# A change to a kernel

A Trainium2 kernel in Tile. Each change is traced through the code before it is run; then its result is given, and at the end why.

## The inputs

From the reference program:

~~~python
D_MODEL = 1024
BATCH = 1
SEQ = 512
DEPTH = 2
CTX_LEN = 256
GRID_W = 64
Q_BLOCK = 128
ROPE_THETA = 10000.0
EPS = 1e-6
F_GROUPS = 4
F_GROUP_DIM = 128
F_WIDTH = F_GROUPS * F_GROUP_DIM
MLA_HEADS = 8
MLA_Q_RANK = 256
MLA_KV_RANK = 256
MLA_NOPE_DIM = 64
MLA_ROPE_DIM = 32
MLA_QK_DIM = MLA_NOPE_DIM + MLA_ROPE_DIM
MLA_V_DIM = 64
MLA_WIDTH = MLA_HEADS * MLA_V_DIM
GQA_HEADS = 8
GQA_KV_HEADS = 2
GQA_GROUP = GQA_HEADS // GQA_KV_HEADS
GQA_HEAD_DIM = 64
GQA_WIDTH = GQA_HEADS * GQA_HEAD_DIM
GQA_KV_WIDTH = GQA_KV_HEADS * GQA_HEAD_DIM
N_BRANCHES = 3
D_FF = 4 * D_MODEL
N_MOD = 6
KV_COLS = MLA_KV_RANK + MLA_ROPE_DIM + 2 * GQA_KV_WIDTH
KV_SPLITS = (MLA_KV_RANK, MLA_KV_RANK + MLA_ROPE_DIM, MLA_KV_RANK + MLA_ROPE_DIM + GQA_KV_WIDTH)
REST_SPLITS = (F_WIDTH, F_WIDTH + MLA_Q_RANK, F_WIDTH + MLA_Q_RANK + GQA_WIDTH)
IN_COLS = KV_COLS + F_WIDTH + MLA_Q_RANK + GQA_WIDTH + N_BRANCHES * D_MODEL
kernel_name = "hybrid_fourier_mla_gqa_dit_prefix"
def setup_inputs(seed: int = 0) -> dict:
    key = jax.random.key(seed)
    ks = iter(jax.random.split(key, 32))
    def nrm(shape, scale):
        return jax.random.normal(next(ks), shape, jnp.float32) * scale
    def gain(shape):
        return 1.0 + nrm(shape, 0.02)
    L, D = DEPTH, D_MODEL
    beta = (8.0 * DEPTH) ** -0.25
    return {
        "x": nrm((BATCH, SEQ, D), 1.0),
        "c": nrm((BATCH, D), 1.0),
        "ctx": nrm((BATCH, CTX_LEN, D), 1.0),
        "c_ctx": nrm((D,), 1.0),
        "w_ada": nrm((L, D, N_MOD * D), 0.5 * D ** -0.5),
        "b_ada": nrm((L, N_MOD * D), 0.01),
        "w_in": nrm((L, D, IN_COLS), D ** -0.5),
        "b_gate": nrm((L, N_BRANCHES * D), 0.01),
        "mla_q_g": gain((L, MLA_Q_RANK)),
        "mla_kv_g": gain((L, MLA_KV_RANK)),
        "w_uq": nrm((L, MLA_Q_RANK, MLA_HEADS * MLA_QK_DIM), MLA_Q_RANK ** -0.5),
        "w_uk": nrm((L, MLA_KV_RANK, MLA_HEADS * MLA_NOPE_DIM), MLA_KV_RANK ** -0.5),
        "w_uv": nrm((L, MLA_KV_RANK, MLA_HEADS * MLA_V_DIM), MLA_KV_RANK ** -0.5),
        "gqa_q_g": gain((L, GQA_HEAD_DIM)),
        "gqa_k_g": gain((L, GQA_HEAD_DIM)),
        "w_fo": nrm((L, F_WIDTH, D), F_WIDTH ** -0.5),
        "w_mo": nrm((L, MLA_WIDTH, D), MLA_WIDTH ** -0.5),
        "w_go": nrm((L, GQA_WIDTH, D), GQA_WIDTH ** -0.5),
        "w_o": nrm((L, D, D), beta * D ** -0.5),
        "ln1_g": gain((L, D)),
        "ln1_b": nrm((L, D), 0.02),
        "w1": nrm((L, D, D_FF), D ** -0.5),
        "w2": nrm((L, D_FF, D), beta * D_FF ** -0.5),
        "ln2_g": gain((L, D)),
        "ln2_b": nrm((L, D), 0.02),
    }
def setup_inputs(seed=0):
    import zlib
    import numpy as np
    out = dict(_drawn_inputs(seed))
    spreads = {}
    factors = {'ctx': 8.0,
     'c_ctx': 5.103,
     'b_ada': 6.855,
     'b_gate': 8.0,
     'mla_q_g': 8.0,
     'mla_kv_g': 8.0,
     'w_uq': 8.0,
     'w_uk': 8.0,
     'w_uv': 2.696,
     'gqa_q_g': 8.0,
     'gqa_k_g': 8.0,
     'w_go': 2.734}
    for name, (base, spread) in spreads.items():
        noise = np.random.default_rng([zlib.crc32(name.encode()), seed]).standard_normal(out[name].shape)
        drawn = base * np.exp(spread * noise) if base else spread * noise
        out[name] = __import__('jax').numpy.asarray(drawn.astype(out[name].dtype))
    for name, factor in factors.items():
        out[name] = (out[name] * factor).astype(out[name].dtype)
    return out
~~~

## The kernel

This version passes the check below. Parts that the changes do not touch are left out, as marked.

~~~python
import itertools
import math
from contextlib import ExitStack
import numpy as np
import concourse.bass as bass
import concourse.tile as tile
from concourse import mybir
F32 = mybir.dt.float32
F32R = mybir.dt.float32r
AF = mybir.ActivationFunctionType
ALU = mybir.AluOpType
AXX = mybir.AxisListType.X
# ... lines 13 to 15 left out
D = 1024
SEQ = 512
# ... lines 18 to 25 left out
OFF_F, OFF_CQ, OFF_QG, OFF_GATE = 544, 1056, 1312, 1824
NGRP = 8
def shape_tables():
# ... lines 29 to 34 left out
    rows = np.repeat(np.arange(SEQ // 64), 64).astype(np.float32)
# ... lines 36 to 74 left out
class Act:
    def __init__(self, *parts):
        self.parts = [p if isinstance(p, list) else [(0, p.shape[1], p)] for p in parts]
    def at(self, part, k, sl=slice(None)):
        for k0, k1, t in self.parts[part]:
            if k0 <= k < k1:
                return t[:, k - k0, sl]
    def cols(self, part, sl):
        return [(k0, k1, t[:, :, sl]) for k0, k1, t in self.parts[part]]
class Build:
    def __init__(self, tc, A):
        self.tc, self.nc, self.A = tc, tc.nc, A
        self.es = ExitStack()
# ... lines 88 to 90 left out
    def pool(self, es, name, bufs=1, space=None, side=None):
        kw = {}
        if space is not None:
            kw["space"] = space
        if side is not None:
            kw["side"] = side
        if space is not DRAM:
            kw["reuse_waits"] = "tile"
        return es.enter_context(self.tc.tile_pool(name=name, bufs=bufs, **kw))
    def t(self, pool, shape, tag, dt=F32, bufs=None):
        self.n += 1
        kw = {} if bufs is None else {"bufs": bufs}
        return pool.tile(list(shape), dt, tag=tag, name=f"{tag}_{self.n}", **kw)
    def raw(self, pieces, shape):
        r = self.t(self.wp, shape, "raw", bufs=3)
        for sl, v in pieces:
            self.nc.sync.dma_start(r[sl], v)
        return r
    def split(self, src, shape):
        nc = self.nc
        hi = self.t(self.wp, shape, "wh", F32R, bufs=self.NW)
        lo = self.t(self.wp, shape, "wl", F32R, bufs=self.NW)
        nc.scalar.copy(hi, src)
        nc.vector.tensor_sub(lo, src, hi.bitcast(F32))
        return hi, lo
    def split_to(self, hi, lo, src):
        self.nc.scalar.copy(hi, src)
        self.nc.vector.tensor_sub(lo, src, hi.bitcast(F32))
    def chain(self, out, terms):
        n = len(terms)
        for i, (l, r) in enumerate(terms):
            self.nc.tensor.matmul(out, l, r, start=(i == 0), stop=(i == n - 1))
    def bank(self):
        return self.t(self.ps, [128, 512], "one", bufs=4)
    def two(self):
        return self.t(self.ps, [128, 2, 512], "two", bufs=2)
    def w(self, name, l):
        return self.A[name][l].rearrange("(k p) n -> p k n", p=128)
    def unitsA(self, view, c0, nchunk, K=8):
        for g in range(0, nchunk, 2):
            us = [tuple(self.t(self.wp, [128, K, 128], x, F32R, bufs=self.NW) for x in ("wh", "wl")) for _ in range(2)]
            for q in range(2):
                ks = slice(q * K // 2, (q + 1) * K // 2)
                r = self.raw([(slice(None), view[:, ks, c0 + g * 128:c0 + (g + 2) * 128])], [128, K // 2, 256])
                for u in range(2):
# ... lines 136 to 141 stand in the diff
        out = []
        for g in range(0, nk, kper):
            n = min(kper, nk - g)
            pieces = []
            c = 0
            for a, b in colpieces:
                pieces.append(((slice(None), slice(None), slice(c, c + b - a)), view[:, k0 + g:k0 + g + n, a:b]))
                c += b - a
            r = self.raw(pieces, [128, n, ncol])
            hi, lo = self.split(r, [128, n, ncol])
            out += [(hi[:, k], lo[:, k]) for k in range(n)]
        return out
    def termsA(self, unit, act, sl=slice(None), K=8):
        hi, lo = unit
        ts = []
        for k in range(K):
            ts += [(hi[:, k, :], act.at(0, k, sl)), (hi[:, k, :], act.at(1, k, sl)), (lo[:, k, :], act.at(0, k, sl))]
        return ts
    def termsB(self, lh, units, cols=slice(None)):
        ts = []
        for k, (hi, lo) in enumerate(units):
            a, b = lh(k)
            ts += [(a, hi[:, cols]), (a, lo[:, cols]), (b, hi[:, cols])]
        return ts
    def rstd(self, ms, n):
# ... lines 167 to 179 stand in the diff
        return mv[:, 0:1], rs
    def neg_mean(self, mu, rs):
        nb = self.t(self.sm, [128, 1], "nb", bufs=2)
        self.nc.vector.scalar_tensor_tensor(nb, mu, -1.0, rs, op0=ALU.mult, op1=ALU.mult)
        return nb
    def modulate(self, x, pool, cols, act, sl, quick):
        nc = self.nc
        mu, rs = self.ln_stats(x)
        nb = self.neg_mean(mu, rs)
        yield
        xn = self.t(pool, [128, D], "xn", bufs=2)
        nc.scalar.activation(xn, x, AF.Identity, bias=nb, scale=rs)
        yield
        ps = self.two()
# ... lines 194 to 196 left out
        for j in range(8):
            src = ps[:, j // 4, (j % 4) * 128:(j % 4 + 1) * 128]
            if quick and j % 2:
                nc.vector.tensor_scalar(h[:, j], src, cols[:, 0, j:j + 1], cols[:, 1, j:j + 1], op0=ALU.mult, op1=ALU.add)
            else:
                nc.scalar.activation(h[:, j], src, AF.Identity, bias=cols[:, 1, j:j + 1], scale=cols[:, 0, j:j + 1])
        yield
        for (k0, k1, hi), (_, _, lo) in zip(act.cols(0, sl), act.cols(1, sl)):
            if quick and k1 - k0 == 8:
                for a in (0, 4):
                    nc.scalar.copy(hi[:, a:a + 4], h[:, a:a + 4])
                    nc.vector.tensor_sub(lo[:, a:a + 4], h[:, a:a + 4], hi[:, a:a + 4].bitcast(F32))
# ... lines 209 to 215 stand in the diff
            if i < n:
                live.append(start(i))
                i += 1
# ... lines 219 to 224 stand in the diff
        nc.sync.dma_start(cc[:, 0, :], A["c"][0].rearrange("(k p) -> p k", p=128))
        nc.scalar.dma_start(cc[:, 1, :], A["c_ctx"].rearrange("(k p) -> p k", p=128))
        th = self.t(self.sm, [128, 2, 8], "th", bufs=1)
        nc.scalar.activation(th, cc, AF.Tanh, scale=0.5)
        s = self.t(self.sm, [128, 2, 8], "silu", bufs=1)
        nc.vector.scalar_tensor_tensor(s, th, 1.0, cc, op0=ALU.add, op1=ALU.mult)
        nc.vector.tensor_scalar_mul(s, s, 0.5)
        self.s = s
    def mod_start(self, pool):
        nc, A = self.nc, self.A
        view = self.w("w_ada", 0)
        ws = {}
        for g in range(4):
            for q in (0, 3, 1, 2):
                w = ws[q, g] = self.t(pool, [128, 2, 512], "ada", bufs=8)
                nc.sync.dma_start(w, view[:, 2 * g:2 * g + 2, q * 512:(q + 1) * 512])
        acc = [self.t(pool, [128, 512], f"macc{s}", bufs=1) for s in range(2)]
        bc = self.t(pool, [128, 16], "bc")
        nc.scalar.dma_start(bc, A["b_ada"][0, 0:2048].rearrange("(k p) -> p k", p=128))
        ps = [self.bank() for _ in range(3)]
        for g in range(4):
            for q in (0, 3, 1, 2):
                w = ws[q, g]
                for e in range(2):
# ... lines 249 to 252 left out
                    for s in range(2):
                        sc = self.s[:, s, k:k + 1]
                        if k == 0:
                            nc.vector.tensor_scalar_mul(acc[s], w[:, e, :], sc)
                        else:
                            nc.vector.scalar_tensor_tensor(acc[s], w[:, e, :], sc, acc[s], op0=ALU.mult, op1=ALU.add)
        pc = self.bank()
# ... lines 260 to 265 left out
        for s in range(2):
            for j in range(4):
                nc.tensor.matmul(cols[:, s, 12 + j:13 + j], acc[s][:, j * 128:(j + 1) * 128], self.onef, start=True, stop=True)
        for s in range(2):
            dst = self.mc[0][0][s]
            nc.vector.tensor_add(dst[:, 1, :], cols[:, s, 0:8], bc[:, 0:8])
            nc.vector.scalar_tensor_tensor(dst[:, 0, :], cols[:, s, 8:16], 1.0, bc[:, 8:16], op0=ALU.add, op1=ALU.add)
    def mod_chunk(self, l, q, streams, pool):
        nc, A = self.nc, self.A
        view = self.w("w_ada", l)
        acc = [self.t(pool, [128, 512], f"macc{s}", bufs=1) for s in range(streams)]
        b = self.t(pool, [1, 512], "mb", bufs=1)
        nc.sync.dma_start(b, A["b_ada"][l, q * 512:(q + 1) * 512].unsqueeze(0))
        for g in range(4):
            r = self.raw([(slice(None), view[:, 2 * g:2 * g + 2, q * 512:(q + 1) * 512])], [128, 2, 512])
            for k in range(2):
                for s in range(streams):
                    sc = self.s[:, s, 2 * g + k:2 * g + k + 1]
                    if g == 0 and k == 0:
                        nc.vector.tensor_scalar_mul(acc[s], r[:, k, :], sc)
                    else:
                        nc.vector.scalar_tensor_tensor(acc[s], r[:, k, :], sc, acc[s], op0=ALU.mult, op1=ALU.add)
            yield
        hl = [self.split(acc[s], [128, 512]) for s in range(streams)]
        yield
# ... lines 291 to 297 stand in the diff
    def mod_chunks(self, l, qs, pool):
        for q, streams in qs:
            yield from self.mod_chunk(l, q, streams, pool)
    def load_cols(self, l, sub, s):
        nc = self.nc
        o = 3 * sub * D
        dst = self.mc[l][sub][s]
        m = self.mods[l][s]
        nc.sync.dma_start(dst[:, 1, :], m[o:o + D].rearrange("(k p) -> p k", p=128))
        nc.sync.dma_start(dst[:, 0, :], m[o + D:o + 2 * D].rearrange("(k p) -> p k", p=128))
        nc.vector.tensor_scalar_add(dst[:, 0, :], dst[:, 0, :], 1.0)
    def cfg(self, l):
        self.l = l
        if l == 0:
            self.T, self.NB, self.NH, self.NT = TALL, 384, 2, 6
        else:
            self.T, self.NB, self.NH, self.NT = SEQ, 512, 1, 4
        self.TPH = self.NB // 128
    def block(self, shape, dt=F32R, small=False):
        return self.t(self.hbB if small else self.hbA, shape, "hbB" if small else "hbA", dt)
    def where(self, i):
        h, o = divmod(i, self.TPH)
        return h, slice(o * 128, (o + 1) * 128)
    def halves(self):
        return [(h, slice(h * self.NB, (h + 1) * self.NB)) for h in range(self.NH)]
    def tile_list(self):
        return list(range(self.NT)) + ([4, 5] if self.l else [])
    def xrow(self, l, i):
# ... lines 326 to 332 stand in the diff
            fp = self.pool(es, f"f{l}", side="right")
            cd = self.t(fp, [128, 2, 256], "cd", F32R)
            cs = self.t(fp, [128, 2, 2, 4, 258], "cs", F32R)
            if l == 0:
                cc = self.t(fp, [128, 2, 2, 2, 256], "cc", F32R)
            def tables():
                r = self.raw([(slice(None), A["dft_d"])], [128, 256])
                self.split_to(cd[:, 0], cd[:, 1], r)
                for x in range(2):
                    for v in range(2):
                        r = self.raw([(slice(None), A["dft_s"][:, x, 2 * v:2 * v + 2])], [128, 2, 258])
                        self.split_to(cs[:, 0, x, 2 * v:2 * v + 2], cs[:, 1, x, 2 * v:2 * v + 2], r)
                if l == 0:
                    r = self.raw([(slice(None), A["dft_c"])], [128, 2, 2, 256])
                    self.split_to(cc[:, 0], cc[:, 1], r)
            def group(g):
# ... lines 349 to 356 stand in the diff
                yield
                ab = self.block([128, 2, NT, 256], small=True)
                for i in range(0, NT, 2):
                    ps = self.bank().rearrange("p (a b) -> p a b", a=2)
                    for e in range(2):
                        s = slice((i + e) * 128, (i + e + 1) * 128)
                        self.chain(ps[:, e, :], [(u[:, 0, s], cd[:, 0]), (u[:, 0, s], cd[:, 1]), (u[:, 1, s], cd[:, 0])])
                    self.split_to(ab[:, 0, i:i + 2, :], ab[:, 1, i:i + 2, :], ps)
                yield
                pa, pb = self.bank(), self.bank()
                for v, p in ((1, pb), (0, pa)):
# ... lines 368 to 371 left out
                    self.chain(p[:, :258], ts)
# ... lines 373 to 377 left out
                if l == 0:
                    p = self.bank()
# ... lines 380 to 384 left out
                    self.chain(p[:, :256], ts)
                    nc.scalar.copy(f[:, 512:768], p[:, :256])
                nc.sync.dma_start(self.oT[l][0][g], f)
            self.skew(4, group, newest=True)
    def small_proj(self, l, hT, es_mla, es_gqa):
        nc, A = self.nc, self.A
        T, NT = self.T, self.NT
        mp = self.pool(es_mla, f"mla{l}", side="right")
        gp = self.pool(es_gqa, f"gqa{l}", side="right")
# ... lines 394 to 398 left out
        QG = [self.block([128, 8, 384] if l == 0 else [128, 4, 512], small=True) for _ in range(2)]
        self.qgv = (lambda h, i: QG[i // 3][:, h, (i % 3) * 128:(i % 3 + 1) * 128]) if l == 0 else (lambda h, i: QG[h // 4][:, h % 4, i * 128:(i + 1) * 128])
        view = self.w("w_in", l)
        with ExitStack() as es:
            tp = self.pool(es, f"sp{l}")
            def rope_tables(nm, scale):
                rt = self.raw([(slice(None), A["rope_g"])], [128, 2, 6, 64])
                tab = self.t(tp, [128, 2, 6, 64], "tab")
                gr = self.t(tp, [128, 64], "gr", bufs=1)
                nc.sync.dma_start(gr, A[nm][l].partition_broadcast(128))
# ... lines 409 to 509 left out
            def queries(g):
                def f(units, tab, i):
                    ps = proj(units, i, 256)
                    psv = ps[:, :256].rearrange("p (h d) -> p h d", h=4)
                    sq = self.t(tp, [128, 4, 64], "qb", bufs=1)
# ... lines 515 to 542 left out
            ):
                if tabs:
                    tab = rope_tables(*tabs)
                units = self.unitsB(view, 0, 8, cols)
                for i in tiles:
                    nxt = f(units, tab if f is not ckv else None, i)
# ... lines 549 to 554 left out
    def gates(self, l, hT, tp):
        nc, A = self.nc, self.A
# ... lines 557 to 569 left out
        for j, unit, h, sl in order():
# ... lines 571 to 577 left out
        for _ in mods:
# ... lines 579 to 586 left out
        for _ in a:
            pass
    def score_steps(self, hd):
        nc = self.nc
        qf, kf, rs, col = hd["qf"], hd["kf"], hd["rs"], hd["col"]
# ... lines 592 to 610 left out
    def value_steps(self, hd):
        nc = self.nc
        vf, dst = hd["vf"], hd["dst"]
        st = {}
# ... lines 615 to 617 left out
                nc.tensor.transpose(pt[:, i * 128:(i + 1) * 128], hd["ex"][:, i, tt * 128:(tt + 1) * 128], self.ident)
# ... lines 619 to 650 left out
        T = [lambda t=t: tr(t) for t in range(6)]
# ... lines 652 to 656 left out
    def branch_out(self, l, pool, b):
        nc = self.nc
        NB = self.NB
        view = self.w("w_go" if b else "w_fo", l)
        def rows(sl):
# ... lines 662 to 673 left out
        nxt = weights(0)
        store = lambda: None
        for h, sl in self.halves():
            o = rows(sl)
            for j in range(8):
# ... lines 679 to 685 left out
                for k in range(4):
                    for n, (p, q) in enumerate(((0, 0), (0, 1), (1, 0))):
                        nc.tensor.matmul(ps[:, :NB], w[:, p, k], o[:, k, q], start=(k == 0 and n == 0), stop=(k == 3 and n == 2))
                    if k == 1 and (j < 7 or h < self.NH - 1):
                        nxt = weights((j + 1) % 8)
# ... lines 691 to 706 left out
    def run_heads(self, heads, fill, then=None):
# ... lines 708 to 711 left out
        for n in range(len(heads) + 1):
# ... lines 713 to 715 left out
            T, V = self.value_steps(prev) if prev else ([], [])
            T, V, S = T[::-1], V[::-1], S[::-1]
            pop = lambda q: q.pop()() if q else None
# ... lines 719 to 736 left out
    def normalise(self, l, branch, grp, rs, pairs):
        nc = self.nc
        NT, T = self.NT, self.T
# ... lines 740 to 761 left out
    def gqa_heads(self, l):
        NT = self.NT
# ... lines 764 to 776 left out
    def head(self, l, branch, grp, g, qf, kf, vf, prep):
        if g == 0:
            self.grp_state = {"rs": self.t(self.sm, [128, self.NT, 4], "rsum", bufs=2), "pairs": [None, None]}
        st = self.grp_state
# ... lines 781 to 787 left out
    def mla_weights(self, l):
        nc, A = self.nc, self.A
# ... lines 790 to 794 left out
        def weights(p):
            raw = self.t(self.wp, [128, 2, 3, 128], "raw", bufs=3)
# ... lines 797 to 804 left out
    def mla(self, l, ap, fill):
        nc, A = self.nc, self.A
        T, NT, NB = self.T, self.NT, self.NB
        with ExitStack() as es:
# ... lines 809 to 812 left out
            for e in range(2):
                r = slice(64, 128) if e == 0 else slice(0, 64)
                nc.vector.tensor_copy(kb[e][r], self.kr4[r].bitcast(F32))
            V = [self.block([128, 6, 4, 2, 64], small=(l == 1 and g == 1)) for g in range(2)]
            uv, ws, weights = self.uvw
            uv = [(uv[0][:, k], uv[1][:, k]) for k in range(2)]
            for tt in range(6):
                s = slice(tt * 128, (tt + 1) * 128)
                ps = self.bank()
                self.chain(ps, self.termsB(lambda k: (self.ckvT[:, k, 0, s], self.ckvT[:, k, 1, s]), uv))
                for g in range(2):
                    src = ps[:, g * 256:(g + 1) * 256].rearrange("p (h d) -> p h d", h=4)
                    self.split_to(V[g][:, tt, :, 0, :], V[g][:, tt, :, 1, :], src)
            heads = []
            qbs = {}
            def prep(h):
                e = h % 2
                wh, wl = ws[h // 2]
                if e == 0:
                    qbs[h // 2] = self.block([128, 2, 2, T], small=True)
                    for th in range(2):
                        s = slice(th * 384, (th + 1) * 384)
                        ps = self.bank()
# ... lines 836 to 838 left out
                        self.chain(ps[:, :384], ts)
                        for f in range(2):
                            r = slice(f * 64, (f + 1) * 64)
                            self.split_to(kb[f][r, 0, s], kb[f][r, 1, s], ps[r, :384])
                qb = qbs[h // 2]
                for hf, s in self.halves():
                    ps = self.bank()
# ... lines 846 to 848 left out
                    self.chain(ps[:, :NB], ts)
                    qs = self.t(ap, [128, NB], "ot", bufs=2)
                    nc.vector.tensor_tensor(qs, ps[:, :NB], tq[:, e, s], op=ALU.mult)
                    self.split_to(qb[:, e, 0, s], qb[:, e, 1, s], qs)
                if e == 1 and h < 7:
                    weights(h // 2 + 1)
            for h in range(8):
                e = h % 2
                def qf(i, h=h, e=e):
                    s = slice(i * 128, (i + 1) * 128)
                    qb = qbs[h // 2]
                    return [qb[:, e, 0, s], qb[:, e, 0, s], qb[:, e, 1, s]]
                def kf(sl, e=e):
                    return [kb[e][:, 0, sl], kb[e][:, 1, sl], kb[e][:, 0, sl]]
                def vf(tt, h=h):
                    return V[h // 4][:, tt, h % 4].rearrange("p a b -> p (a b)")
                heads.append(self.head(l, 1, h // 4, h % 4, qf, kf, vf, lambda h=h: prep(h)))
            self.run_heads(heads, fill)
# ... lines 867 to 873 stand in the diff
            for jp in range(0, 8, 2):
                hi, lo = gen.next()
                for e in range(2):
                    c = slice(e * 128, (e + 1) * 128)
                    g = self.t(tp, [128, T], "g", bufs=6)
                    nc.sync.dma_start(g, self.gT[l][8 + jp + e])
                    y = self.t(tp, [128, T], "y", bufs=6)
                    nc.sync.dma_start(y, self.yG[l][jp + e])
                    for h, sl in self.halves():
                        ps = self.bank()
                        ts = []
                        for k in range(4):
                            oh, ol = (self.om[k // 2][:, k % 2, part, sl] for part in range(2))
                            ts += [(hi[:, k, c], oh), (hi[:, k, c], ol), (lo[:, k, c], oh)]
                        self.chain(ps[:, :NB], ts)
                        nc.vector.scalar_tensor_tensor(g[:, sl], g[:, sl], 1.0, ps[:, :NB], op0=ALU.add, op1=ALU.mult)
                        nc.vector.tensor_add(y[:, sl], y[:, sl], g[:, sl])
                        mh, ml = M[h].at(0, jp + e), M[h].at(1, jp + e)
                        nc.scalar.activation(mh, y[:, sl], AF.Copy, scale=0.5)
                        nc.vector.scalar_tensor_tensor(ml, y[:, sl], 0.5, mh.bitcast(F32), op0=ALU.mult, op1=ALU.subtract)
        return M
    def unitsM(self, name, l):
        b = self
        view = self.w(name, l)
        class G:
            j = 0
            def next(s):
                c = slice(s.j * 256, (s.j + 1) * 256)
                s.j += 1
                r = b.raw([(slice(None), view[:, :, c])], [128, 4, 256])
                return b.split(r, [128, 4, 256])
        return G()
    def affine_rows(self, pool, name, l):
# ... lines 907 to 915 stand in the diff
        yield
    def alloc_hT2(self):
        if self.l == 0:
            return Act(self.block([128, 8, self.NB]), self.block([128, 8, self.NB]))
        hi = [(k, k + 4, self.block([128, 4, self.NB], small=True)) for k in (0, 4)]
        lo = self.block([128, 8, self.NB])
        return Act(hi, [(0, 4, lo[:, 0:4]), (4, 8, lo[:, 4:8])])
    def out_proj(self, l, M, rp, lp):
        nc, A = self.nc, self.A
        NT = self.NT
# ... lines 926 to 932 stand in the diff
            gm = []
            for s in range(2 if l == 0 else 1):
                g = self.t(lp, [128, 512], f"gm{s}")
                nc.sync.dma_start(g, self.mods[l][s][2 * D + ch * 512:2 * D + (ch + 1) * 512].partition_broadcast(128))
                gm.append(g)
            def part(i):
                h, ts = self.where(i)
                xh = self.t(lp, [128, 512], "xh", bufs=2)
                nc.sync.dma_start(xh, self.xrow(l, i)[:, c])
                ps = self.bank()
                self.chain(ps, self.termsB(lambda k: (M[h].at(0, k, ts), M[h].at(1, k, ts)), units))
                r = rows[i]
                nc.vector.tensor_tensor(r[:, c], ps, gm[0 if i < 4 else 1], op=ALU.mult)
                nc.vector.scalar_tensor_tensor(r[:, c], xh, ALPHA, r[:, c], op0=ALU.mult, op1=ALU.add)
            def last(i):
# ... lines 948 to 954 stand in the diff
                    hT.append(self.alloc_hT2())
                yield from self.modulate(r, lp, self.mc[l][1][0 if i < 4 else 1], hT[h], ts, i == NT - 1)
# ... lines 957 to 966 stand in the diff
        v1, v2 = self.w("w1", l), self.w("w2", l)
        acc = [self.t(rp, [128, D], "r") for _ in range(NT)]
        es = ExitStack()
        up = self.pool(es, f"u{l}")
        mods = self.mod_chunks(1, [(q, 2 if q < 4 else 1) for q in range(12)], up) if l == 0 else iter(())
        gms = []
        def w2_terms(U, units, i, half):
            h, o = divmod(i, self.TPH)
            s = slice(o * 128, (o + 1) * 128)
            return self.termsB(lambda k: (U[h][:, k, 0, s], U[h][:, k, 1, s]), units[half])
        for g in range(NGRP):
            if g % 2 == 0:
# ... lines 979 to 1001 stand in the diff
                for ch in range(2):
                    c = slice(ch * 512, (ch + 1) * 512)
                    units = {ch: self.unitsB(v2, g * gcf, gcf, [(ch * 512, (ch + 1) * 512)])}
                    for i in range(NT):
                        ps = self.bank()
                        self.chain(ps, w2_terms(U, units, i, ch))
                        if i % 3 == 2:
                            next(mods, None)
                        if g == 0:
                            nc.scalar.copy(acc[i][:, c], ps)
                        else:
                            nc.vector.tensor_add(acc[i][:, c], acc[i][:, c], ps)
            if g == NGRP - 3:
                for _ in mods:
                    pass
            if g == NGRP - 2:
                for i in range(NT):
                    if i in (0, 4):
# ... lines 1020 to 1032 stand in the diff
        g2, b2 = self.affine_rows(lp, "ln2_g", l), self.affine_rows(lp, "ln2_b", l)
        units = {ch: self.unitsB(v2, (NGRP - 1) * gcf, gcf, [(ch * 512, (ch + 1) * 512)]) for ch in range(2)}
        def tile(i):
            r = acc[i]
            for ch in range(2):
                c = slice(ch * 512, (ch + 1) * 512)
                ps = self.bank()
                self.chain(ps, w2_terms(U, units, i, ch))
                t = self.t(lp, [128, 512], "yg", bufs=2)
# ... lines 1042 to 1050 stand in the diff
        self.NW = 5
        self.KEEP = 8
        self.LATE = 3
        cp = self.pool(es, "const")
        self.sm = self.pool(es, "small")
        self.wp = self.pool(es, "w")
        self.ps = self.pool(es, "ps", space=PSUM)
        dp = self.pool(es, "dram", space=DRAM)
        self.ident = self.t(cp, [128, 128], "ident")
        nc.scalar.dma_start(self.ident, A["ident"])
# ... lines 1061 to 1073 left out
        self.mods = [[dt([6 * D], f"md{l}{s}") for s in range(2)] for l in range(2)]
        T = [TALL, SEQ]
# ... lines 1076 to 1079 left out
        self.x1 = [[dt([128, D], f"x1{l}{i}") for i in range(T[l] // 128)] for l in range(2)]
        self.xs = [dt([128, D], f"xs{i}") for i in range(4)]
        hb_es = ExitStack()
# ... lines 1083 to 1085 left out
        hT = [Act(self.block([128, 8, 384]), self.block([128, 8, 384])) for _ in range(2)]
        with ExitStack() as e2:
            lp = self.pool(e2, "p1", side="right")
            sf = self.t(lp, [4, 2, 128], "self")
            nc.scalar.dma_start(sf, A["sel"])
            nc.vector.tensor_copy(self.sel, sf)
            self.mod_start(lp)
            xT = [self.block([128, 8, 384], F32, small=True) for _ in range(2)]
            for i in range(6):
                x = self.t(lp, [128, D], "x", bufs=3)
                nc.scalar.dma_start(x, self.xrow(0, i))
                mu, rs = self.ln_stats(x)
                nb = self.neg_mean(mu, rs)
                nc.scalar.activation(x, x, AF.Identity, bias=nb, scale=rs)
# ... lines 1100 to 1103 left out
                nc.scalar.copy(xT[h][:, :, o * 128:(o + 1) * 128], ps.rearrange("p a (b c) -> p (a b) c", b=4))
            fgen = self.unitsA(self.w("w_in", 0), OFF_F, 4)
            first = [next(fgen), next(fgen)]
            for j in range(8):
                for h, segs in ((0, ((0, 384, 0),)), (1, ((0, 128, 0), (128, 384, 1)))):
                    for a, b, s in segs:
                        m = self.mc[0][0][s]
                        nc.gpsimd.tensor_scalar(xT[h][:, j, a:b], xT[h][:, j, a:b], m[:, 0, j:j + 1], m[:, 1, j:j + 1], op0=ALU.mult, op1=ALU.add)
# ... lines 1112 to 1118 stand in the diff
                nt = len(self.tile_list())
                gates = self.gates(l, hT, gtp)
                self.interleave(self.small_proj(l, hT, em, eg), 3 * nt + 2 * self.NT, gates, 24 * self.NH - self.LATE)
                heads = self.gqa_heads(l)
                first_scores = heads[0]["scores"] = self.score_steps(heads[0])
                for _ in range(4):
                    first_scores.pop(0)()
                    next(gates, None)
                for _ in gates:
                    pass
            with ExitStack() as ea:
                ap = self.ap = self.pool(ea, f"at{l}")
                steps, calls = 32 * self.NH, 9 * (7 if l == 0 else 6)
                fill = self.branch_out(l, ap, 0)
                self.run_heads(heads, self.paced(fill, steps, calls), lambda: self.mla_weights(l))
                eg.close()
                fill = itertools.chain(fill, self.branch_out(l, ap, 2))
                self.mla(l, ap, self.paced(fill, steps - self.KEEP, calls))
                for _ in fill:
                    pass
            em.close()
            M = self.merge(l)
            if l == 0:
                for s in range(2):
# ... lines 1143 to 1155 stand in the diff
                for s in range(2):
                    self.load_cols(1, 0, s)
                nxt = {}
                def after(i, r):
                    if i < 4:
                        nc.sync.dma_start(self.xs[i], r)
                    if not nxt:
                        hb_es.close()
                        self.hbA = self.pool(hb_es, "hbA1", bufs=3)
                        nxt["h"] = [Act(self.block([128, 8, 512]), self.block([128, 8, 512]))]
                        c = self.block([128, 2, 8, 256])
                        self.hTc = Act(c[:, 0], c[:, 1])
                    act, j = (nxt["h"][0], i) if i < 4 else (self.hTc, i - 4)
                    yield from self.modulate(r, lp, self.mc[1][0][0 if i < 4 else 1], act, slice(j * 128, (j + 1) * 128), i == 5)
            else:
# ... lines 1171 to 1181 stand in the diff
        "gqa_q_g", "gqa_k_g", "w_fo", "w_mo", "w_go", "w_o", "ln1_g", "ln1_b", "w1", "w2", "ln2_g", "ln2_b"]
def program(nc, arrays):
    A = {n: nc.dram_tensor(f"in_{n}_dram", a.shape, mybir.dt.from_np(a.dtype), kind="ExternalInput").ap() for n, a in arrays.items()}
    A["out"] = nc.dram_tensor("out_0_dram", (1, SEQ, D), F32, kind="ExternalOutput").ap()
    with tile.TileContext(nc) as tc:
        Build(tc, A).run()
def kernel(**inputs):
    import concourse.bacc as bacc
    from concourse.bass_utils import run_bass_kernel_spmd
# ... lines 1191 to 1196 left out
~~~

## The check

Each version is built for the chip and then run in the instruction-level simulator with its race detector on. The run must end, and the outputs must be finite and agree with the reference within bounds. A version can fail by a data race, a semaphore race, a deadlock, NaN or inf, wrong values, a read of memory that it has not written, or a refusal by the build. The simulator fills memory that was never written with NaN and refuses most reads of bytes that still belong to an earlier tile. Tile gives a tile its slot at its first write; tiles of one tag take their slots in the order in which the code first writes them, while other ready work may be reordered; a deadlock over slots is found when the kernel is built.

## Change 1, to the kernel above

~~~diff
--- before.py
+++ after.py
@@ -136,6 +136,14 @@
                     self.split_to(us[u][0][:, ks], us[u][1][:, ks], r[:, :, u * 128:(u + 1) * 128])
             yield us[0]
             yield us[1]
+    def ahead(self, view, c0, n):
+        out = []
+        for u in range(n):
+            r = self.raw([(slice(None), view[:, :, c0 + u * 128:c0 + (u + 1) * 128])], [128, 8, 128])
+            hi, lo = (self.t(self.wx, [128, 8, 128], x, F32R, bufs=self.NX) for x in ("xh", "xl"))
+            self.split_to(hi, lo, r)
+            out.append((hi, lo))
+        return out
     def unitsB(self, view, k0, nk, colpieces):
         ncol = sum(b - a for a, b in colpieces)
         kper = min(1024 // ncol, nk)
@@ -167,13 +175,17 @@
         nc = self.nc
         nc.gpsimd.tensor_scalar_add(ms, ms, EPS)
         nc.gpsimd.tensor_tensor(ms, ms, self.mhalf[:, :n], op=ALU.pow)
-    def ln_stats(self, x):
+    def half_stats(self, x, st, i):
+        self.nc.vector.bn_stats(st[:, i], x[:, i * 512:(i + 1) * 512])
+    def ln_stats(self, x, st=None):
         nc = self.nc
-        st = self.t(self.sm, [128, 2, 6], "st", bufs=2)
+        known = st is not None
+        if not known:
+            st = self.t(self.sm, [128, 2, 6], "st", bufs=2)
         mv = self.t(self.sm, [128, 2], "mv", bufs=3)
         rs = self.t(self.sm, [128, 1], "rs", bufs=3)
-        for i in range(2):
-            nc.vector.bn_stats(st[:, i], x[:, i * 512:(i + 1) * 512])
+        for i in range(known, 2):
+            self.half_stats(x, st, i)
         nc.vector.bn_aggr(mv, st)
         nc.vector.tensor_scalar_add(rs, mv[:, 1:2], EPS)
         nc.gpsimd.tensor_tensor(rs, rs, self.mhalf[:, 0:1], op=ALU.pow)
@@ -209,7 +221,7 @@
             else:
                 nc.scalar.copy(hi, h[:, k0:k1])
                 (nc.vector if quick else nc.gpsimd).tensor_tensor(lo, h[:, k0:k1], hi.bitcast(F32), op=ALU.subtract)
-    def skew(self, n, start, newest=False):
+    def skew(self, n, start, newest=False, fill=iter(())):
         live = []
         i = 0
         while i < n or live:
@@ -219,6 +231,8 @@
             for g in live[::-1] if newest else list(live):
                 if next(g, self) is self:
                     live.remove(g)
+            if i == n:
+                next(fill, None)
     def silu(self):
         nc, A = self.nc, self.A
         cc = self.t(self.sm, [128, 2, 8], "cc", bufs=1)
@@ -291,7 +305,7 @@
         for s in range(streams):
             ps = self.bank()
             self.chain(ps[:1, :], [(self.one[:, 0:1], x) for x in hl[s]])
-            r = self.t(pool, [1, 512], "mrow", bufs=1)
+            r = acc[s][0:1, :]
             nc.vector.tensor_add(r, ps[:1, :], b)
             nc.sync.dma_start(self.mods[l][s][q * 512:(q + 1) * 512].unsqueeze(0), r)
         yield
@@ -326,7 +340,7 @@
         if l == 0:
             return self.A["x"][0, i * 128:(i + 1) * 128, :] if i < 4 else self.A["ctx"][0, (i - 4) * 128:(i - 3) * 128, :]
         return self.xs[i]
-    def fourier(self, l, hT, units):
+    def fourier(self, l, hT, units, pre):
         nc, A = self.nc, self.A
         T, NT = self.T, self.NT
         with ExitStack() as es:
@@ -349,8 +363,11 @@
                 unit = next(units)
                 u = self.t(fp, [128, 2, T], "u", F32R, bufs=2)
                 for h, sl in self.halves():
-                    ps = self.bank()
-                    self.chain(ps[:, :self.NB], self.termsA(unit, hT[h]))
+                    if g < len(pre):
+                        ps = pre[g]
+                    else:
+                        ps = self.bank()
+                        self.chain(ps[:, :self.NB], self.termsA(unit, hT[h]))
                     self.split_to(u[:, 0, sl], u[:, 1, sl], ps[:, :self.NB])
                 if g == 0:
                     tables()
@@ -867,7 +884,7 @@
     def merge(self, l):
         nc, A = self.nc, self.A
         T, NB = self.T, self.NB
-        M = [Act(*[self.block([128, 8, NB], small=(l == 0 and h == 0)) for _ in range(2)]) for h in range(self.NH)]
+        M = [Act(*[self.block([128, 8, NB], small=(l == 0 and h == 1)) for _ in range(2)]) for h in range(self.NH)]
         with ExitStack() as es:
             tp = self.pool(es, f"mt{l}", side="right")
             gen = self.unitsM("w_mo", l)
@@ -907,9 +924,9 @@
         r = self.t(pool, [128, D], name)
         self.nc.sync.dma_start(r, self.A[name][l].partition_broadcast(128))
         return r
-    def ln_affine(self, x, g, b):
+    def ln_affine(self, x, g, b, st):
         nc = self.nc
-        mu, rs = self.ln_stats(x)
+        mu, rs = self.ln_stats(x, st)
         nc.vector.scalar_tensor_tensor(x, x, mu, g, op0=ALU.subtract, op1=ALU.mult)
         yield
         nc.vector.scalar_tensor_tensor(x, x, rs, b, op0=ALU.mult, op1=ALU.add)
@@ -926,7 +943,17 @@
         g1, b1 = self.affine_rows(lp, "ln1_g", l), self.affine_rows(lp, "ln1_b", l)
         view = self.w("w_o", l)
         rows = [self.t(rp, [128, D], "r") for _ in range(NT)]
+        sts = [self.t(self.sm, [128, 2, 6], "str", bufs=NT) for _ in range(NT)]
         hT = []
+        v1 = self.w("w1", l)
+        n = self.NB if self.NH == 2 else 256
+        pre = []
+        def start():
+            for unit in self.early:
+                ps = self.bank()
+                self.chain(ps[:, :n], self.termsA(unit, hT[0], slice(0, n)))
+                pre.append(ps)
+                yield
         for ch in range(2):
             c = slice(ch * 512, (ch + 1) * 512)
             units = self.unitsB(view, 0, 8, [(ch * 512, (ch + 1) * 512)])
@@ -948,7 +975,7 @@
                 part(i)
                 yield
                 r = rows[i]
-                yield from self.ln_affine(r, g1, b1)
+                yield from self.ln_affine(r, g1, b1, sts[i])
                 nc.sync.dma_start(self.x1[l][i], r)
                 h, ts = self.where(i)
                 if ts.start == 0:
@@ -957,10 +984,12 @@
             if ch == 0:
                 for i in range(NT):
                     part(i)
+                    self.half_stats(rows[i], sts[i], 0)
+                self.early = self.ahead(v1, 0, self.NX)
             else:
-                self.skew(NT, last)
-        return hT
-    def mlp(self, l, hT, rp, lq):
+                self.skew(NT, last, fill=start())
+        return hT, pre
+    def mlp(self, l, hT, pre, rp, lq):
         nc, A = self.nc, self.A
         NT, NB, T = self.NT, self.NB, self.T
         gcf = DFF // NGRP // 128
@@ -979,23 +1008,25 @@
                 U = [self.t(up, [128, gcf, 2, NB], "u", F32R, bufs=self.NH) for _ in range(self.NH)]
             else:
                 U = [self.block([128, gcf, 2, NB], small=(l == 0)) for _ in range(self.NH)]
-            def w1(j, unit, h, n0, n):
-                ps = self.bank()
-                self.chain(ps[:, :n], self.termsA(unit, hT[h], slice(n0, n0 + n)))
+            def w1(j, unit, h, n0, n, ps=None):
+                if ps is None:
+                    ps = self.bank()
+                    self.chain(ps[:, :n], self.termsA(unit, hT[h], slice(n0, n0 + n)))
                 a = self.t(up, [128, NB], "relu", bufs=2)
                 nc.scalar.activation(a[:, :n], ps[:, :n], AF.Relu)
-                q = self.t(up, [128, NB], "sq", bufs=2)
-                nc.vector.scalar_tensor_tensor(q[:, :n], ps[:, :n], 0.0, a[:, :n], op0=ALU.max, op1=ALU.mult)
-                self.split_to(U[h][:, j, 0, n0:n0 + n], U[h][:, j, 1, n0:n0 + n], q[:, :n])
+                nc.vector.scalar_tensor_tensor(a[:, :n], ps[:, :n], 0.0, a[:, :n], op0=ALU.max, op1=ALU.mult)
+                self.split_to(U[h][:, j, 0, n0:n0 + n], U[h][:, j, 1, n0:n0 + n], a[:, :n])
                 next(mods, None)
-            gen = self.unitsA(v1, g * gcf * 128, gcf)
             if g == 0:
-                us = list(gen)
+                us = self.early
                 for h, n0, n in [(h, 0, NB) for h in range(2)] if self.NH == 2 else [(0, 0, 256), (0, 256, 256)]:
                     for j, unit in enumerate(us):
-                        w1(j, unit, h, n0, n)
+                        w1(j, unit, h, n0, n, pre.pop(0) if pre else None)
+                for j, unit in enumerate(self.unitsA(v1, len(us) * 128, gcf - len(us)), len(us)):
+                    for h in range(self.NH):
+                        w1(j, unit, h, 0, NB)
             else:
-                for j, unit in enumerate(gen):
+                for j, unit in enumerate(self.unitsA(v1, g * gcf * 128, gcf)):
                     for h in range(self.NH):
                         w1(j, unit, h, 0, NB)
             if g < NGRP - 1:
@@ -1020,13 +1051,12 @@
                         gm = self.t(lq, [128, D], "gm", bufs=1 if l else 2)
                         nc.sync.dma_start(gm, self.mods[l][0 if i < 4 else 1][5 * D:6 * D].partition_broadcast(128))
                         gms.append(gm)
-                    x1 = self.t(lq, [128, D], "x1", bufs=1)
-                    nc.sync.dma_start(x1, self.x1[l][i])
+                    x1 = self.raw([(slice(None), self.x1[l][i])], [128, D])
                     nc.gpsimd.tensor_tensor(acc[i], acc[i], gms[-1], op=ALU.mult)
                     nc.vector.scalar_tensor_tensor(acc[i], x1, ALPHA, acc[i], op0=ALU.mult, op1=ALU.add)
         es.close()
         return acc, U, w2_terms, gcf, gms
-    def mlp_end(self, l, acc, U, w2_terms, gcf, gms, lp, after):
+    def mlp_end(self, l, acc, U, w2_terms, gcf, gms, lp, after, fill):
         nc, A = self.nc, self.A
         NT = self.NT
         v2 = self.w("w2", l)
@@ -1042,9 +1072,9 @@
                 nc.vector.tensor_tensor(t, ps, gms[0 if i < 4 else 1][:, c], op=ALU.mult)
                 nc.gpsimd.tensor_tensor(r[:, c], r[:, c], t, op=ALU.add)
             yield
-            yield from self.ln_affine(r, g2, b2)
+            yield from self.ln_affine(r, g2, b2, None)
             yield from after(i, r)
-        self.skew(NT, tile)
+        self.skew(NT, tile, fill=fill)
     def run(self):
         tc, nc, A = self.tc, self.nc, self.A
         es = self.es
@@ -1112,7 +1142,11 @@
                     self.split_to(hT[h].at(0, j), hT[h].at(1, j), xT[h][:, j, :])
         for l in range(DEPTH):
             self.cfg(l)
-            self.fourier(l, hT, itertools.chain(first, fgen) if l == 0 else self.unitsA(self.w("w_in", l), OFF_F, 4))
+            if l == 0:
+                self.fourier(l, hT, itertools.chain(first, fgen), [])
+            else:
+                self.fourier(l, hT, itertools.chain(self.early, self.unitsA(self.w("w_in", l), OFF_F + 256, 2)), pre)
+                exf.close()
             em, eg = ExitStack(), ExitStack()
             with ExitStack() as e2:
                 gtp = self.pool(e2, f"gt{l}")
@@ -1143,13 +1177,16 @@
                     self.load_cols(0, 1, s)
             else:
                 self.load_cols(1, 1, 0)
+            self.NX = 2 if l == 0 else 4
+            ex = ExitStack()
+            self.wx = self.pool(ex, f"wx{l}", side="right")
             er = ExitStack()
             rp = self.pool(er, f"rows{l}", bufs=self.NT, side="right")
             with ExitStack() as e2:
                 lp = self.pool(e2, f"op{l}", side="right")
-                hT = self.out_proj(l, M, rp, lp)
+                hT, pre = self.out_proj(l, M, rp, lp)
             lq = self.pool(er, f"lq{l}", side="right")
-            acc, U, w2t, gcf, gms = self.mlp(l, hT, rp, lq)
+            acc, U, w2t, gcf, gms = self.mlp(l, hT, pre, rp, lq)
             e2 = ExitStack()
             lp = self.pool(e2, f"le{l}", side="right")
             if l == 0:
@@ -1171,11 +1208,25 @@
                 def after(i, r):
                     nc.sync.dma_start(A["out"][0, i * 128:(i + 1) * 128, :], r)
                     yield
-            self.mlp_end(l, acc, U, w2t, gcf, gms, lp, after)
+            pre = []
+            def begin():
+                ps = [self.bank() for _ in self.early]
+                for s in (slice(0, 256), slice(256, 512)):
+                    for unit, p in zip(self.early, ps):
+                        self.chain(p[:, s], self.termsA(unit, nxt["h"][0], s))
+                        yield
+                pre.extend(ps)
+            if l == 0:
+                self.early = self.ahead(self.w("w_in", 1), OFF_F, 2)
+            self.mlp_end(l, acc, U, w2t, gcf, gms, lp, after, begin() if l == 0 else iter(()))
             if l == 0:
                 hT = nxt["h"]
             e2.close()
             er.close()
+            if l == 0:
+                exf = ex
+            else:
+                ex.close()
         hb_es.close()
         es.close()
 _INS = ["x", "c", "ctx", "c_ctx", "w_ada", "b_ada", "w_in", "b_gate", "mla_q_g", "mla_kv_g", "w_uq", "w_uk", "w_uv",
~~~

### Trace

1. The hunks in order.
 - `ahead`: new helper. It loads units [128, 8, 128] through `raw`, then splits them into tags `xh`/`xl` in pool `self.wx` with `bufs=self.NX`.
 - `half_stats`, `ln_stats(x, st=None)`: statistics of the first 512 columns may be taken earlier.
 - `skew`: new `fill`, advanced once per round when `i == n`.
 - `mod_chunk`: the row result goes into `acc[s][0:1, :]` instead of tag `mrow`.
 - `fourier`: the first groups may take a finished PSUM bank from `pre`.
 - `merge`: `small` moves from h = 0 to h = 1 at l = 0.
 - `ln_affine`: takes `st`.
 - `out_proj`: `sts` (tag `str`), `v1`, `pre`, the generator `start`, `self.early`, and `fill=start()`.
 - `mlp`: `w1` may receive a bank, `sq` is merged into `relu`, `us = self.early`, and the remaining units follow.
 - `x1` goes through `raw`.
 - `mlp_end`: gains `fill`.
 - `run`: pool `wx`, `self.NX`, `begin`, and `exf`.

2. `half_stats` and `sts`. With ch = 0, `part(i)` writes `r[:, 0:512]`, then `bn_stats` fills `st[:, 0]`. With ch = 1, `part(i)` writes columns 512 to 1023 and `ln_stats` runs `range(True, 2)`, that is i = 1 only. `bn_aggr` then reads both halves, each written. Tag `str` has `bufs=NT` and NT tiles per layer, 6 then 4. With `st` None, `range(False, 2)` gives both trips. This closes.

3. `mod_chunk`. `hl` is formed from `acc[s]` by `self.split` before `r = acc[s][0:1, :]` is written. The write starts on partition 0, the same as `ps[:1, :]` and `b`, and only one input is in PSUM. The next chunk's first write to `macc` follows the DMA of `r` in program order, so the slot of `bufs=1` is released by that DMA. This closes.

4. `w1`. `a` is written by the Relu, then overwritten in place by `max(ps, 0) * a`, with identical shape and step, and read by `split_to`. The in-place access is exact, element on element, and `ps` is the single PSUM input. This closes.

5. `ahead` in `out_proj`. `self.NX` and `self.wx` are set in `run` before `out_proj`. For l = 0 there are 2 units and 2 slots per tag; for l = 1 there are 4 and 4. The pool opens on the right before `rows`, and `er.close()` precedes its own close. At l = 0 it survives into `fourier` of layer 1 as `exf`, which closes after that call has shut its own pool. Each unit is written before any use. The full pool total cannot be formed, because the pools' other contents are partly left out.

6. PSUM banks. Tag `one` has 4 slots. At l = 0 `start` holds 2 of them. At l = 1 it holds 4, and its first call comes after the last `part` has taken its bank; `modulate` uses `two`. In `mlp` with g = 0, `pre.pop(0)` consumes them in unit order: `n = 384` for h = 0 at l = 0, and 256 columns for (0, 0, 256) at l = 1. The shapes agree. In `begin` each chain into `p[:, s]` completes before another opens in the same bank, so the bit clearing of the `first_mm` flag, which the Trainium skill's PSUM page applies to the bank's bits and not its data, does no harm.

7. When does `fill` run, against the writes it needs? The body of `skew` is wholly printed: each round starts one generator, advances every live one once, and then executes `if i == n: next(fill, None)`. For l = 0, n = 6. Round 0 sets i to 1, and round 5 sets i to 6. The first `next(fill)` is therefore at the end of round 5, not after the generators have ended.

8. How far is each tile then? In `last(i)` the yields are: after `part` (1); in `ln_affine`, after the first `scalar_tensor_tensor` (2) and after the second (3); in `modulate`, after `neg_mean` (4), after `xn` (5), and after the loop that writes `h` (6). Only past yield 6 does `modulate` write `hi` and `lo`, which are the slices of `hT`. A generator therefore needs 7 advances. Tile i is started and first advanced in round i, so its `hT` slice is written in round i + 6.
 - Tile 0: round 6. Tile 1: round 7. Tile 2: round 8.
 - At the end of round 5, tile 0 has had 6 advances and stands at yield 6; tile 1 stands at yield 5; tile 2 stands at yield 4.
 Lines 194 to 196 are left out. Any yield among them would only make the writes later.

9. What does the first `next(fill)` issue? `start` runs `self.chain(ps[:, :n], self.termsA(unit, hT[0], slice(0, n)))` with n = 384, and yields only after that. `hT[0]` is present in the list, since `hT.append(self.alloc_hT2())` ran on tile 0's fourth advance, in round 3. So no Python index error hides the access. The matmuls read `act.at(0, k, 0:384)` and `act.at(1, k, 0:384)` for k = 0 to 7, and no instruction emitted so far has written any of these bytes.

10. Could Tile put the read after the write by itself? It derives its dependencies from the order in which the code issues accesses. Here the read comes first, so the later `hi`/`lo` copies could only be ordered after the read, as writes that follow a read. The tile gets a slot at its first write, and at this point it has had none. No later line repeats the chain: `w1` takes the popped bank and skips its own matmuls when `ps` is given.

11. The second unit's chain comes in round 6. Only tile 0's 128 columns are written by then; columns 128 to 383 are not.

12. Layer 1 of `out_proj`: n = 4, the first fill comes in round 3, columns 0 to 255 are read, and tiles 0 and 1 are written in rounds 6 and 7. Units 0 to 2 go in rounds 3 to 5, before any write, and unit 3 goes in round 6, after tile 0 only.

13. `begin` in `mlp_end`: the tile generator has one yield, two in `ln_affine` and three in `modulate`, so the count is the same. `nxt["h"]` exists from round 3. The chains over 0:256 run in rounds 5 and 6, while tiles 0 and 1 are written in rounds 6 and 7. The fault repeats there. The extend comes on the fifth call, in round 9, which is reached.

14. `merge`: M[0] now takes `hbA` and M[1] takes `hbB`. The slot counts for layer 0 are left out, so no claim is made.

15. Weighing. The read in step 9 is certain on every schedule, since it is fixed by the order of emission, and it is the earliest of the three sites. NaN in the output would only be a consequence of that read. Slot waits in `merge` and space for `wx` are possible but undecided by the printed lines. The forecast is a read of `hT[0]` before anything has written it.

Verdict before the run: it reads memory that it has not written, or goes out of bounds (chance of passing: 5 in 100).

### Result

The version was refused by the build.

~~~text
AssertionError: In a pool, same tags must have the same bufs, align_bytes and offset, but bufs 4 != 6 or align_bytes 32 != 32 or offset None != None for str
  line 1238, in program: Build(tc, A).run()
  line 1187, in run: hT, pre = self.out_proj(l, M, rp, lp)
  line 946, in out_proj: sts = [self.t(self.sm, [128, 2, 6], "str", bufs=NT) for _ in range(NT)]
  line 103, in t: return pool.tile(list(shape), dt, tag=tag, name=f"{tag}_{self.n}", **kw)
~~~

## Trying a fix

The pool `small` lives through both layers, yet `sts` asks for tag `str` with `bufs=NT`: 6 in layer 0, 4 in layer 1. The message's "bufs 4 != 6" is that second call, reached from `out_proj`. Step 2 counted the tiles but missed this rule. A constant 6 serves both layers; `xh`/`xl` also vary, but in pools named per layer. The build stopped before the fault of steps 7 to 13 could be judged. Tile i writes its `hT` columns in round i + 6, while `fill` starts in round n - 1, so `start` and `begin` read before the writes. A repair must hold each chain until its columns' tiles have ended: 3 or 2 tiles in `start`, 2 then 4 in `begin`. `skew` can count these.

~~~diff
--- before.py
+++ after.py
@@ -233,4 +233,5 @@
                     live.remove(g)
             if i == n:
+                self.done = n - len(live)
                 next(fill, None)
     def silu(self):
@@ -944,5 +945,5 @@
         view = self.w("w_o", l)
         rows = [self.t(rp, [128, D], "r") for _ in range(NT)]
-        sts = [self.t(self.sm, [128, 2, 6], "str", bufs=NT) for _ in range(NT)]
+        sts = [self.t(self.sm, [128, 2, 6], "str", bufs=6) for _ in range(NT)]
         hT = []
         v1 = self.w("w1", l)
@@ -950,4 +951,6 @@
         pre = []
         def start():
+            while self.done < n // 128:
+                yield
             for unit in self.early:
                 ps = self.bank()
@@ -1213,4 +1216,6 @@
                 ps = [self.bank() for _ in self.early]
                 for s in (slice(0, 256), slice(256, 512)):
+                    while self.done < s.stop // 128:
+                        yield
                     for unit, p in zip(self.early, ps):
                         self.chain(p[:, s], self.termsA(unit, nxt["h"][0], s))
~~~

`str` now has one count. In layer 0 `start` fills in rounds 8 and 9; in layer 1 rounds 7 to 9 give three banks, and `w1` computes the fourth itself because `pre` is empty. `begin` runs in rounds 7 to 10 and extends `pre` in round 11, the last. Every read then follows its writes. Remaining risks are the space for `wx` beside the other right-hand pools and slot waits over `hbA` and `hbB` after the move in `merge`. Chance of passing: 66 in 100.

The patched version was refused by the build.

~~~text
ValueError: Not enough space for pool "u0" with 33 kb per partition, max_allocated=0 in MemoryType.SB. There was 31.78125 kb per partition left
  Pool allocated at kernel.py:99
  line 1250, in kernel: program(nc, arrays)
  line 1243, in program: Build(tc, A).run()
  line 1236, in run: es.close()
~~~

### A second try, on top of the first

The run shows the `str` fault gone; it had hidden a second one, a shortage of space. Pool `u0` wants 33 kb and finds 31.78125. In layer 0 it holds `u`, two tiles of 4 * 2 * 384 words, 24 kb; `relu`, two of 1.5 kb, 3 kb; `macc0` and `macc1`, 4 kb; and `mb`, 2 kb. That sums to 33. The pressure comes from the change's `wx0`: `xh` and `xl`, two tiles each of 4 kb, 16 kb, open beside it; dropping `sq` and `mrow` did not free enough. 1.21875 kb must go without giving up the units loaded early. `mb` spends 2 kb on one row, read only by the final adds. Loading that row through `raw` just before them suffices; loaded first, it would hold one of three slots across four further loads.

~~~diff
--- before.py
+++ after.py
@@ -290,6 +290,4 @@
         view = self.w("w_ada", l)
         acc = [self.t(pool, [128, 512], f"macc{s}", bufs=1) for s in range(streams)]
-        b = self.t(pool, [1, 512], "mb", bufs=1)
-        nc.sync.dma_start(b, A["b_ada"][l, q * 512:(q + 1) * 512].unsqueeze(0))
         for g in range(4):
             r = self.raw([(slice(None), view[:, 2 * g:2 * g + 2, q * 512:(q + 1) * 512])], [128, 2, 512])
@@ -304,4 +302,5 @@
         hl = [self.split(acc[s], [128, 512]) for s in range(streams)]
         yield
+        b = self.raw([(slice(None), A["b_ada"][l, q * 512:(q + 1) * 512].unsqueeze(0))], [1, 512])
         for s in range(streams):
             ps = self.bank()
~~~

`u0` falls to 31 kb against 31.78125 left, and the row fits the `raw` slot of 4 kb. No yield separates its load from the adds, which need only work issued earlier, so its slot comes free. The gating of the first try stands. The main risk is another pool: `f1` now lies beside `wx0`, and `wx1` takes 32 kb in layer 1, with totals that rest partly on left-out lines. Slot order in `merge` is the other. Chance of passing: 66 in 100.

The patched version passed the check.

The pass confirms the constant count for `str` and 31 kb as small enough for `u0`. It does not prove the gates on `self.done`, which no run tested alone, and the patched version was not run on a chip. The patch cures the faults for the check. It gives up one early chain in layer 1, left to `w1`, and the early load of the `b_ada` row.

## Why change 1 failed

Within one pool a tag keeps one `bufs` for as long as the pool is open, a rule that the first message states. Before the change, the printed tags of `small` had fixed counts.

The run of the first patch showed a second rule: pools open together share a partition's bytes, and a pool costs the sum over its tags of `bufs` times the largest tile. Before the change no `wx0` stood beside `u0`.

On a chip. The build refuses this version, so no program exists and nothing reaches a chip.

The trace in hindsight. Step 2 went wrong. It wrote "Tag `str` has `bufs=NT` and NT tiles per layer, 6 then 4" and closed. It checked that the slots suffice within each layer and took for granted that a tag may change its count between layers.

Step 15's ranking fails too: the builder stopped at layer 1's `out_proj` before any simulation. Step 15 and step 5 left the space for `wx` open, and there a second refusal did follow, at `u0`.

The early reads of steps 7 to 13 follow from the printed code, but no run showed them, since the build refused the only version that held them; the first patch already had the gates. The patched version lacks them. `self.done` holds `start` until round 8 in layer 0 and round 7 in layer 1, when tiles 0 to 2, or tiles 0 and 1, are written. In `begin` the chains over 0:256 wait for round 7, and the first over 256:512 falls in round 9, when tile 3 is written. These round numbers take it that the left-out lines 194 to 196 hold no yield; the gates count ended tiles, so they hold either way.

To carry over. When a change adds a tag whose `bufs` depends on the layer, find where its pool is created: in a pool that outlives the layer the count must be the same at every `tile()` call, while a pool made anew per layer may take a new one. When it adds a pool, sum the tags of each pool that is open beside it.
